# A change to a kernel

A Trainium2 kernel in Tile. Each change is traced through the code before it is run; then its result is given, and at the end why.

## The inputs

From the reference program:

~~~python
D_MODEL = 4096
BATCH = 1
SEQ = 256
DEPTH = 1
A_KDIM = 128
A_VDIM = 128
A_WIDTH = D_MODEL // 2
A_HEADS = A_WIDTH // A_VDIM
A_KWIDTH = A_HEADS * A_KDIM
CHUNK = 64
B_HEAD_DIM = 128
B_WIDTH = D_MODEL // 2
B_HEADS = B_WIDTH // (2 * B_HEAD_DIM)
B_QK_WIDTH = B_HEADS * 2 * B_HEAD_DIM
Q_BLOCK = 128
NORM_EPS = 1e-6
SUBLN_EPS = 1e-5
NEG_INF = -1e30
kernel_name = "hgrn2_diffattn_gated_hybrid"
_drawn_inputs = setup_inputs
def setup_inputs(seed: int = 0) -> dict:
    key = jax.random.key(seed)
    ks = jax.random.split(key, 16)
    n_in = 2 * A_KWIDTH + 2 * A_WIDTH + 2 * B_QK_WIDTH + 2 * B_WIDTH + 2 * D_MODEL
    f32 = jnp.float32
    return {
        "x": jax.random.normal(ks[0], (BATCH, SEQ, D_MODEL), f32),
        "norm_w": 1.0 + 0.02 * jax.random.normal(ks[1], (DEPTH, D_MODEL), f32),
        "w_in": jax.random.normal(ks[2], (DEPTH, D_MODEL, n_in), f32) * D_MODEL ** -0.5,
        "lower_bound_table": 1.0 + 0.1 * jax.random.normal(ks[3], (DEPTH + 1, A_KWIDTH), f32),
        "hgrn_norm_w": 1.0 + 0.02 * jax.random.normal(ks[4], (DEPTH, A_VDIM), f32),
        "lambda_q1": 0.1 * jax.random.normal(ks[5], (DEPTH, B_HEAD_DIM), f32),
        "lambda_k1": 0.1 * jax.random.normal(ks[6], (DEPTH, B_HEAD_DIM), f32),
        "lambda_q2": 0.1 * jax.random.normal(ks[7], (DEPTH, B_HEAD_DIM), f32),
        "lambda_k2": 0.1 * jax.random.normal(ks[8], (DEPTH, B_HEAD_DIM), f32),
        "subln_w": 1.0 + 0.02 * jax.random.normal(ks[9], (DEPTH, 2 * B_HEAD_DIM), f32),
        "w_branch_a": jax.random.normal(ks[10], (DEPTH, A_WIDTH, D_MODEL), f32) * A_WIDTH ** -0.5,
        "w_branch_b": jax.random.normal(ks[11], (DEPTH, B_WIDTH, D_MODEL), f32) * B_WIDTH ** -0.5,
        "w_out": jax.random.normal(ks[12], (DEPTH, D_MODEL, D_MODEL), f32) * D_MODEL ** -0.5,
        "final_w": 1.0 + 0.02 * jax.random.normal(ks[13], (D_MODEL,), f32),
    }
def setup_inputs(seed=0):
    import zlib
    import numpy as np
    out = dict(_drawn_inputs(seed))
    spreads = {}
    factors = {'norm_w': 3.172,
     'hgrn_norm_w': 8.0,
     'lambda_q1': 2.817,
     'lambda_k2': 8.0,
     'subln_w': 8.0,
     'final_w': 2.882}
    for name, (base, spread) in spreads.items():
        noise = np.random.default_rng([zlib.crc32(name.encode()), seed]).standard_normal(out[name].shape)
        drawn = base * np.exp(spread * noise) if base else spread * noise
        out[name] = __import__('jax').numpy.asarray(drawn.astype(out[name].dtype))
    for name, factor in factors.items():
        out[name] = (out[name] * factor).astype(out[name].dtype)
    return out
~~~

## The kernel

This version passes the check below.

~~~python
from collections import deque
from contextlib import ExitStack
import concourse.bass as bass
import concourse.tile as tile
from concourse import mybir
from concourse.masks import make_identity
from concourse._compat import with_exitstack
F32 = mybir.dt.float32
F32R = mybir.dt.float32r
AF = mybir.ActivationFunctionType
ALU = mybir.AluOpType
AX = mybir.AxisListType
PSUM = bass.MemoryType.PSUM
DRAM = bass.MemoryType.DRAM
P = 128
D = 4096
S = 256
KT = D // P
CHUNK = 64
NCH = S // CHUNK
HPG = 4
A_GROUPS = 4
A_HEADS = 16
B_HEADS = 8
BHPG = 2
NORM_EPS = 1e-6
SUBLN_EPS = 1e-5
NEG = -1e30
LAM_INIT = 0.2
SCALE = 128 ** -0.5
PIECE = 2048
LOAD_AHEAD = 3
HALF = PIECE // 2
SPLIT_AHEAD = 5
HEAD = 4
AHEAD = 100
@with_exitstack
def trunk_kernel(ctx, tc, xT, x, nw, w_mix, w_gate, w_branch, w_out, lbt, hnw, lamv, slw, fw, out):
    nc = tc.nc
    act, dve, pool, pe = nc.scalar, nc.vector, nc.gpsimd, nc.tensor
    const = ctx.enter_context(tc.tile_pool(name="const", bufs=1))
    uy = ctx.enter_context(tc.tile_pool(name="uy", bufs=8))
    wraw = ctx.enter_context(tc.tile_pool(name="wraw", bufs=3))
    whi = ctx.enter_context(tc.tile_pool(name="whi", bufs=6))
    wlo = ctx.enter_context(tc.tile_pool(name="wlo", bufs=6))
    sp = ctx.enter_context(tc.tile_pool(name="sp", bufs=7))
    gp = ctx.enter_context(tc.tile_pool(name="gp", bufs=5))
    psb = ctx.enter_context(tc.tile_pool(name="psb", bufs=1, space=PSUM))
    dram = ctx.enter_context(tc.tile_pool(name="dram", bufs=1, space=DRAM))
    def bank(b, names=(0, 1, 2, 3, "P1", "p5", "P6", "P7")):
        return psb.tile([P, 512], F32, name="ps_w", tag=f"b{names.index(b)}")
    def spare(shape, name):
        spare.at += 1
        return psb.tile(shape, F32, name=name, tag=f"b{(6, 7, 4, 5)[spare.at % 4]}")
    spare.at = -1
    def f32(ap):
        return ap.bitcast(F32)
    warm = const.tile([P, 1], F32, name="warm")
    dve.memset(warm, 0.0)
    act.activation(warm, warm, AF.Copy)
    idle = const.tile([P, 512], mybir.dt.bfloat16, name="idle")
    dve.memset(idle, 0.0)
    ps_idle = spare([P, 512], "ps_idle")
    for _ in range(10):
        pe.matmul(ps_idle, idle[:, :P], idle, start=True, stop=True)
    nw_sb = const.tile([P, KT], F32, name="nw_sb")
    pool.dma_start(nw_sb, nw)
    ident = const.tile([P, P], F32, name="ident")
    make_identity(nc, ident)
    ones = const.tile([P, P], F32, name="ones")
    pool.memset(ones, 1.0)
    eps_a = const.tile([P, 1], F32, name="eps_a")
    pool.memset(eps_a, NORM_EPS)
    eps_b = const.tile([P, 1], F32, name="eps_b")
    pool.memset(eps_b, SUBLN_EPS)
    class Stream:
        def __init__(self):
            self.src = []
            self.kind = []
            self.chunks = []
            self.first = []
            self.raw = {}
            self.split = {}
            self.loaded = 0
            self.done = 0
            self.ring = [(whi, wlo)]
            self.at = 0
            self.ahead = SPLIT_AHEAD
        def append(self, src, kind):
            i = len(self.src)
            self.src.append(src)
            self.kind.append(kind)
            self.first.append(len(self.chunks))
            self.chunks.extend((i, c) for c in range(4 if kind == "S" else 2))
        def load_to(self, n):
            while self.loaded < min(n, len(self.src)):
                i = self.loaded
                t = wraw.tile([P, PIECE], F32, name="w", tag="w")
                self.raw[i] = t
                self.loaded += 1
                if i > 1:
                    m = HALF if i < HEAD else PIECE
                    for c in range(0, PIECE, m):
                        self.load_part(i, c, m)
        def load_part(self, i, c, n):
            nc.sync.dma_start(self.raw[i][:, c : c + n], self.src[i][:, c : c + n])
        def tiles(self):
            a, b = self.ring[self.at % len(self.ring)]
            self.at += 1
            hi = a.tile([P, HALF], F32R, name="hi", tag="hi")
            lo = b.tile([P, HALF], F32R, name="lo", tag="lo")
            return hi, lo
        def sums(self, i):
            w = self.raw[i]
            t2 = w[:, 1536:2048]
            dve.tensor_tensor(t2, w[:, 0:512], t2, op=ALU.subtract)
            b = w[:, 512:1536].rearrange("p (a c) -> p a c", a=2)
            dve.tensor_tensor(b, b, t2.unsqueeze(1).to_broadcast([P, 2, 512]), op=ALU.subtract)
        def split_to(self, n):
            while self.done < min(n, len(self.chunks)):
                i, c = self.chunks[self.done]
                self.load_to(i + 1)
                hi, lo = self.tiles()
                with tc.high_priority(AHEAD):
                    o = c * HALF
                    if self.kind[i] == "S":
                        if c == 0:
                            w = self.raw[i]
                            dve.tensor_tensor(w[:, 0:512], w[:, 0:512], w[:, 512:1024], op=ALU.add)
                        if c == 2:
                            self.sums(i)
                        o = (1024, 0, 1536, 512)[c]
                    t = self.raw[i][:, o:]
                    w = 512 if c == 2 else HALF
                    m = HALF // 2 if i < HEAD // 2 else w
                    for k in range(0, w, m):
                        act.activation(hi[:, k : k + m], t[:, k : k + m], AF.Copy)
                        dve.tensor_tensor(lo[:, k : k + m], t[:, k : k + m], f32(hi[:, k : k + m]), op=ALU.subtract)
                if c == (3 if self.kind[i] == "S" else 1):
                    del self.raw[i]
                self.split[self.done] = (hi, lo)
                self.done += 1
        def take(self, i):
            for n in range(self.first[i], self.first[i] + (4 if self.kind[i] == "S" else 2)):
                self.split_to(n + self.ahead)
                yield self.split.pop(n)
    stream = Stream()
    u = [uy.tile([P, 4, 2, S], F32R, name="u", tag="uy") for _ in range(8)]
    def load_x(c, t, k=0, n=4, q=nc.sync):
        q.dma_start(t[:, k : k + n], xT[:, 4 * c + k : 4 * c + k + n, :])
    def split_u(c, t, ut, ks=range(4)):
        for k in ks:
            kt = 4 * c + k
            act.activation(ut[:, k, 0, :], t[:, k, :], AF.Copy, scale=nw_sb[:, kt : kt + 1])
            dve.scalar_tensor_tensor(
                ut[:, k, 1, :], t[:, k, :], nw_sb[:, kt : kt + 1], f32(ut[:, k, 0, :]),
                op0=ALU.mult, op1=ALU.subtract,
            )
    rstd = const.tile([P, 2], F32, name="rstd")
    rstd_bc = const.tile([P, S], F32, name="rstd_bc")
    ssq_x = const.tile([P, 2, 4], F32, name="ssq_x")
    def x_square(i, t):
        r, c = i // 4, i % 4
        nc.sync.dma_start(t, x[r * P : (r + 1) * P, c * 1024 : (c + 1) * 1024])
        act.activation(t, t, AF.Square, accum_out=ssq_x[:, r, c : c + 1])
    def x_rstd():
        ms = const.tile([P, 2], F32, name="ms")
        dve.tensor_reduce(ms, ssq_x, axis=AX.X, op=ALU.add)
        act.activation(ms, ms, AF.Sqrt, scale=1.0 / D, bias=eps_a)
        dve.reciprocal(rstd, ms)
        for t in range(2):
            dve.tensor_scalar(rstd_bc[:, t * P : (t + 1) * P], ident, rstd[:, t : t + 1], None, op0=ALU.mult)
    def x_rstd_bc():
        ps = spare([P, 512], "ps_r")
        pe.matmul(ps[:, :S], ones, rstd_bc, start=True, stop=True)
        act.activation(rstd_bc, ps[:, :S], AF.Copy)
    todo = deque()
    def later(f, pe_=False):
        todo.append((f, pe_))
    def step(n):
        for _ in range(2):
            if not todo or (todo[0][1] and n not in OPEN):
                return
            f, pe_ = todo.popleft()
            if f is not None:
                f()
            if not pe_:
                return
    OPEN = (14, 15, 0, 1, 2)
    plan = []
    def add(srcs, fn, kinds, post=None):
        for n, s in enumerate(srcs):
            stream.append(s, kinds[n])
            plan.append((n, fn, post))
    def run(upto):
        for i in range(run.at, upto):
            n, fn, post = plan[i]
            stream.load_to(i + LOAD_AHEAD)
            for c, (hi, lo) in enumerate(stream.take(i)):
                fn(n, c, hi, lo)
            if post:
                post(n)
            step(n)
        run.at = upto
    run.at = 0
    ORDER = ((0, 1), ("p5", "P1"), ("P6",), ("P7", 2))
    def block(t, n):
        return 2 * t + n
    def wide_unit(srcs, kinds, pf, sf, bank, final, post=None, tail=1, kt0=0, pre=None):
        last = len(srcs) - 1
        left = {}
        for kind in kinds:
            for b in (("P1", "p5", "P6", "P7", 0, 1, 2) if kind == "S" else (0, 0, 1, 1, 2, 2, 3, 3)):
                left[b] = left.get(b, 0) + 3
        mixed = "S" in kinds
        ps, sb, held, todo_b = {}, {}, {}, []
        def mm(b, uh, ul, wh, wl):
            if b not in ps:
                ps[b] = bank(b)
                first = True
            else:
                first = False
            for a, w in ((uh, wh), (uh, wl), (ul, wh)):
                left[b] -= 1
                pe.matmul(ps[b], a, w, start=first, stop=left[b] == 0)
                first = False
            if left[b] == 0:
                todo_b.append(b)
                with tc.high_priority(AHEAD):
                    flush()
        def flush():
            while True:
                for b in todo_b:
                    if b in (0, 1, 2, 3) and mixed and ("c", b) not in sb:
                        continue
                    break
                else:
                    return
                todo_b.remove(b)
                evict(b)
        def evict(b):
            if b in (0, 1, 2, 3):
                final(b // 2, b % 2, ps[b], sb.get(("c", b)))
                return
            t = sb[b] = gp.tile([P, 512], F32, name="ut", tag="gt")
            if b == "P1":
                act.activation(t, ps[b], AF.Copy)
                sb["c", 0] = t
            elif b == "p5":
                act.activation(t, ps[b], AF.Copy)
            elif b == "P6":
                dve.tensor_tensor(t, ps[b], sb["P1"], op=ALU.add)
            else:
                dve.tensor_tensor(t, ps[b], sb["P6"], op=ALU.add)
                sb["c", 2] = t
                dve.tensor_tensor(sb["P6"], sb["p5"], sb["P6"], op=ALU.subtract)
                sb["c", 1] = sb["P6"]
                dve.tensor_tensor(sb["p5"], sb["p5"], t, op=ALU.subtract)
                sb["c", 3] = sb["p5"]
        def plain(n, c, hi, lo, blocks):
            kt = kt0 + 2 * n + c
            for t, m in blocks:
                o = 512 * (m if c else 1 - m)
                uh, ul = (pf[kt // 4][:, kt % 4, a, t * P : (t + 1) * P] for a in range(2))
                mm(block(t, m), uh, ul, hi[:, o : o + 512], lo[:, o : o + 512])
        def fn(n, c, hi, lo):
            if pre and c == 0:
                pre(n)
            if kinds[n] == "S":
                for i, b in enumerate(ORDER[c]):
                    t = {"P1": (0, 0), 0: (0, 1), 2: (1, 1)}.get(b)
                    if t:
                        kt = kt0 + 2 * n + t[1]
                        uh, ul = (pf[kt // 4][:, kt % 4, a, t[0] * P : (t[0] + 1) * P] for a in range(2))
                    else:
                        s = {"p5": 0, "P6": 1, "P7": 2, 1: 3}[b]
                        uh, ul = (sf[kt0 // 2 + n][:, s, a, :] for a in range(2))
                    mm(b, uh, ul, hi[:, i * 512 : (i + 1) * 512], lo[:, i * 512 : (i + 1) * 512])
                return
            if n <= last - tail:
                plain(n, c, hi, lo, [(t, m if c else 1 - m) for t in range(2) for m in range(2)])
                return
            held[n, c] = hi, lo
            if n < last or c == 0:
                return
            for blocks in ([[(t, 1 - m)] for t in range(2) for m in range(2)] if tail == 1
                           else [[(0, 0), (0, 1)], [(1, 0)], [(1, 1)]]):
                for (k, c2), w in held.items():
                    plain(k, c2, *w, blocks)
        add(srcs, fn, kinds, post)
    PLAIN = ["P"] * 16
    def mix(n, s):
        return ["S" if i in s else "P" for i in range(n)]
    def gate_unit(q, kinds, sf, bank, post=None):
        def final(t, n, ps, g):
            if g is None:
                g = gp.tile([P, 512], F32, name="gt", tag="gt")
                act.activation(g, ps, AF.Sigmoid)
            else:
                dve.tensor_tensor(g, ps, g, op=ALU.add)
                act.activation(g, g, AF.Sigmoid)
            pool.dma_start(g_dram[2 * q + n][t], g)
        wide_unit([w_gate[q, n] for n in range(16)], kinds, u, sf, bank, final, post)
    def s_form(f):
        s = gp.tile([P, 4, P], F32, name="s", tag="gt")
        a11, a21, a12, a22 = (f[:, k, t * P : (t + 1) * P] for k in range(2) for t in range(2))
        dve.tensor_tensor(s[:, 0], a21, a22, op=ALU.add)
        dve.tensor_tensor(s[:, 1], s[:, 0], a11, op=ALU.subtract)
        dve.tensor_tensor(s[:, 2], a21, a11, op=ALU.subtract)
        dve.tensor_tensor(s[:, 3], a12, s[:, 1], op=ALU.subtract)
        t = s_pool().tile([P, 4, 2, P], F32R, name="sf", tag="sf")
        act.activation(t[:, :, 0, :], s, AF.Copy)
        dve.tensor_tensor(t[:, :, 1, :], s, f32(t[:, :, 0, :]), op=ALU.subtract)
        return t
    def p_form(ut, k, f):
        act.activation(ut[:, k : k + 2, 0, :], f, AF.Copy)
        dve.tensor_tensor(ut[:, k : k + 2, 1, :], f, f32(ut[:, k : k + 2, 0, :]), op=ALU.subtract)
    def joined(n):
        f = gp.tile([P, 2, S], F32, name="f", tag="gt")
        t, k = u[n // 2], 2 * (n % 2)
        dve.tensor_tensor(f, f32(t[:, k : k + 2, 0, :]), f32(t[:, k : k + 2, 1, :]), op=ALU.add)
        return f
    lb = const.tile([P, A_HEADS], F32, name="lb")
    oml = const.tile([P, A_HEADS], F32, name="oml")
    hnw_sb = const.tile([P, 1], F32, name="hnw_sb")
    slw_sb = const.tile([P, 2], F32, name="slw_sb")
    nlam = const.tile([P, 1], F32, name="nlam")
    cmask = const.tile([P, S], F32, name="cmask")
    o_dram = [dram.tile([P, 4, S], F32, name=f"o_dram{g}") for g in range(8)]
    g_dram = [[dram.tile([P, 512], F32, name=f"g_dram{b}_{t}") for t in range(2)] for b in range(16)]
    def tables():
        t2 = const.tile([P, 2, A_HEADS], F32, name="t2")
        nc.sync.dma_start(t2, lbt)
        nc.sync.dma_start(hnw_sb, hnw)
        nc.sync.dma_start(slw_sb, slw)
        lv = const.tile([P, 4], F32, name="lv")
        nc.sync.dma_start(lv, lamv)
        mxt = const.tile([P, A_HEADS], F32, name="mxt")
        dve.tensor_tensor(mxt, t2[:, 0, :], t2[:, 1, :], op=ALU.max)
        for r in range(2):
            dve.tensor_tensor(t2[:, r, :], t2[:, r, :], mxt, op=ALU.subtract)
        act.activation(t2, t2, AF.Exp)
        dve.tensor_tensor(mxt, t2[:, 0, :], t2[:, 1, :], op=ALU.add)
        dve.reciprocal(mxt, mxt)
        dve.tensor_tensor(lb, t2[:, 0, :], mxt, op=ALU.mult)
        dve.tensor_scalar(oml, lb, -1.0, 1.0, op0=ALU.mult, op1=ALU.add)
        pr = const.tile([P, 2], F32, name="pr")
        dve.tensor_tensor(pr, lv[:, 0:2], lv[:, 2:4], op=ALU.mult)
        ps = spare([P, 512], "ps_l")
        pe.matmul(ps[:, 0:2], ones, pr, start=True, stop=True)
        act.activation(pr, ps[:, 0:2], AF.Exp)
        dve.tensor_tensor(nlam, pr[:, 1:2], pr[:, 0:1], op=ALU.subtract)
        dve.tensor_scalar(nlam, nlam, LAM_INIT, None, op0=ALU.subtract)
        dve.tensor_scalar(slw_sb, slw_sb, 1.0 - LAM_INIT, None, op0=ALU.mult)
        pool.memset(cmask, 1.0)
        pool.memset(cmask.rearrange("p (c s) -> p c s", s=CHUNK)[:, :, 0:1], 0.0)
    SPLIT = (4, 6, 7, 9, 10, 12, 13)
    SPLIT_G = (2, 4, 6, 7, 9, 10, 12, 13, 14)
    us = {}
    s_pools = [sp]
    def s_pool():
        s_pool.at += 1
        return s_pools[s_pool.at % len(s_pools)]
    s_pool.at = -1
    def u_norm(n):
        f = joined(n)
        dve.tensor_tensor(f, f, rstd_bc.unsqueeze(1).to_broadcast([P, 2, S]), op=ALU.mult)
        p_form(u[n // 2], 2 * (n % 2), f)
    def u_sums(which):
        def f(n):
            if n in which:
                us[n] = s_form(joined(n))
        return f
    def more_sums(n):
        if n == 0:
            s_pools[:] = [sp2]
        if n in SPLIT_G and n not in SPLIT:
            us[n] = s_form(joined(n))
    SPLIT_B = (3, 5)
    oh, ol, os = [], {}, {}
    def o_load(n):
        t = ol[n] = gp.tile([P, 2, S], F32, name="ol", tag="gt")
        nc.sync.dma_start(t, o_dram[n // 2][:, 2 * (n % 2) : 2 * (n % 2) + 2])
    def o_split(n):
        if n % 2 == 0:
            oh.append(uy.tile([P, 4, 2, S], F32R, name="oh", tag="uy"))
        f = ol.pop(n)
        p_form(oh[n // 2], 2 * (n % 2), f)
        if n % 8 in SPLIT_B:
            os[n] = s_form(f)
    def o_next(n):
        if n == 0:
            s_pools[:] = [sp]
        if n % 2:
            o_load(n - 1)
            o_load(n)
        if n > 1 and n % 2 == 0:
            o_split(n - 2)
            o_split(n - 1)
    def o_end():
        o_split(14)
        o_split(15)
    y, ys, yl = [], {}, {}
    y_dram = [dram.tile([P, 4, S], F32, name=f"y_dram{b}") for b in range(8)]
    def y_load(n):
        t = yl[n] = gp.tile([P, 2, S], F32, name="yl", tag="gt")
        pool.dma_start(t, y_dram[n // 2][:, 2 * (n % 2) : 2 * (n % 2) + 2])
    def y_split(n):
        if n % 2 == 0:
            y.append(uy.tile([P, 4, 2, S], F32R, name="y", tag="uy"))
        f = yl.pop(n)
        p_form(y[n // 2], 2 * (n % 2), f)
        if n in Y_SPLIT:
            ys[n] = s_form(f)
    Y_SPLIT = (0, 2, 4, 6, 8, 10, 12)
    def y_next(n):
        if n > 0:
            y_split(n - 1)
        y_load(n)
    def branch_unit(q):
        rows, g, merge = {}, {}, []
        def g_load(br):
            for n in range(2):
                for t in range(2):
                    gl = g[t, n] = op.tile([P, 512], F32, name="gl", tag=("fw", "xr")[n], bufs=2)
                    nc.sync.dma_start(gl, g_dram[8 * br + 2 * q + n][t])
        def gated(t, n, ps, c, dst):
            if c is not None:
                dve.tensor_tensor(c, ps, c, op=ALU.add)
                ps = c
            dve.tensor_tensor(dst, ps, g[t, n], op=ALU.mult)
        def a_final(t, n, ps, c):
            if n == 1:
                r = sp2.tile([P, 2, 512], F32, name="rows", tag="sf")
                rows[t, 0], rows[t, 1] = r[:, 0], r[:, 1]
            gated(t, n, ps, c, rows[t, n])
        def b_final(t, n, ps, c):
            gated(t, n, ps, c, g[t, n])
            merge.append((t, n))
            if len(merge) == 4:
                later(add_rows)
                for i in merge:
                    later(lambda i=i: turn(*i), True)
        def add_rows():
            for i in merge:
                dve.tensor_tensor(rows[i], rows[i], g[i], op=ALU.add)
        def turn(t, n):
            ps = spare([P, 4, P], "ps_y")
            for j in range(4):
                pe.transpose(ps[:, j], rows[t, n][:, j * P : (j + 1) * P], ident)
            yt = gp.tile([P, 4, P], F32, name="yt", tag="gt")
            act.activation(yt, ps, AF.Copy)
            pool.dma_start(y_dram[2 * q + n][:, :, t * P : (t + 1) * P], yt)
        def post(n):
            if n == 0:
                g_load(0)
                if q == 0:
                    o_end()
        def post_b(n):
            if n == 0:
                g_load(1)
            if q == 3:
                if n == 0:
                    s_pools[:] = [sp]
                    s_pool.at = -1
                y_next(n)
        wide_unit([w_branch[0, q, n] for n in range(8)], mix(8, SPLIT_B), oh, os, bank, a_final, post)
        wide_unit([w_branch[1, q, n] for n in range(8)], mix(8, SPLIT_B), oh, os, bank, b_final, post_b, kt0=16)
    ssq = const.tile([P, 2, 8], F32, name="ssq_h")
    before = const.tile([P, 2], F32, name="before")
    h_dram = [dram.tile([P, 2, 2, 512], F32, name=f"h_dram{b}") for b in range(3)]
    hb = {}
    last_rows = {}
    def out_rows(t, fwt):
        r = op.tile([P, 1], F32, name="r_h", tag="r_h", bufs=2)
        act.activation(r, ssq[:, t, 7:8], AF.Sqrt, scale=1.0 / D, bias=before[:, t : t + 1])
        dve.reciprocal(r, r)
        q = 0
        for n in (1, 0):
            hs = last_rows[t, n]
            dve.scalar_tensor_tensor(hs, hs, r, fwt[n], op0=ALU.mult, op1=ALU.mult)
            (nc.sync, act)[n].dma_start(out[t * P : (t + 1) * P, 3072 + 512 * n : 3584 + 512 * n], hs)
            hs = hb[1 - n][:, t * 1024 : (t + 1) * 1024]
            act.activation(hs, hs, AF.Copy, scale=r)
            nc.sync.dma_start(out[t * P : (t + 1) * P, 1024 * (1 - n) : 1024 * (2 - n)], hs)
        hs = hb[2][:, t * 1024 : (t + 1) * 1024]
        dve.tensor_scalar(hs, hs, r, None, op0=ALU.mult)
        act.dma_start(out[t * P : (t + 1) * P, 2048:3072], hs)
    def out_unit(q):
        xr, fwt = {}, {}
        def io():
            for m in range(2):
                b = 2 * q + m
                c = slice(b * 512, (b + 1) * 512)
                fwt[m] = op.tile([P, 512], F32, name="fwt", tag="fw", bufs=2)
                pool.dma_start(fwt[m], fw[None, c].to_broadcast([P, 512]))
        def io_x(t):
            for m in range(2):
                b = 2 * q + m
                xr[t, m] = op.tile([P, 512], F32, name="xr", tag="xr", bufs=2)
                nc.sync.dma_start(xr[t, m], x[t * P : (t + 1) * P, b * 512 : (b + 1) * 512])
        def final(t, n, ps, tile_):
            b = 2 * q + n
            xt = xr.pop((t, n))
            dve.tensor_tensor(tile_, ps, tile_, op=ALU.add)
            dve.tensor_tensor(tile_, tile_, xt, op=ALU.add)
            act.activation(xt, tile_, AF.Square, accum_out=ssq[:, t, b : b + 1])
            if q < 3:
                dve.tensor_tensor(tile_, tile_, fwt[n], op=ALU.mult)
                pool.dma_start(h_dram[q][:, t, n], tile_)
            else:
                last_rows[t, n] = tile_
                if n == 0:
                    dve.scalar_tensor_tensor(before[:, t : t + 1], ssq[:, t, 6:7], 1.0 / D, before[:, t : t + 1],
                                             op0=ALU.mult, op1=ALU.add)
                else:
                    out_rows(t, fwt)
            if t == 0 and not xr:
                io_x(1)
        def post(n):
            if n == 10:
                io()
                io_x(0)
            if q == 0:
                if n == 0:
                    y_split(7)
                if n < 4:
                    y_load(8 + n)
                if 0 < n < 5:
                    y_split(7 + n)
                if 6 <= n < 10:
                    y_load(6 + n)
                if 6 < n < 11:
                    y_split(5 + n)
            if q == 3:
                if n in (2, 4, 6):
                    i = n // 2 - 1
                    hb[i] = uy.tile([P, 2048], F32, name="hb", tag="uy")
                    pool.dma_start(hb[i], h_dram[i].rearrange("p t n c -> p (t n c)"))
                if n == 9:
                    dve.tensor_reduce(before, ssq[:, :, 0:6], axis=AX.X, op=ALU.add)
                    dve.tensor_scalar(before, before, 1.0 / D, NORM_EPS, op0=ALU.mult, op1=ALU.add)
        kinds = mix(16, Y_SPLIT if q else Y_SPLIT[4:])
        wide_unit([w_out[q, n] for n in range(16)], kinds, y, ys, bank, final, post, 3 if q == 3 else 1)
    def declare_rest():
        gate_unit(1, mix(16, SPLIT), us, bank, post=more_sums)
        for q in range(2, 7):
            gate_unit(q, mix(16, SPLIT_G), us, bank)
        gate_unit(7, PLAIN, None, bank, post=o_next)
        for q in range(4):
            branch_unit(q)
        for q in range(4):
            out_unit(q)
    with tc.tile_pool(name="tmp", bufs=1) as tmp:
        dist = tmp.tile([P, S], F32, name="dist")
        def big(tag):
            return tmp.tile([P, 4, S], F32, name=tag, tag=tag)
        def fl(t):
            return t.rearrange("p a s -> p (a s)")
        def rows(t):
            return fl(t).rearrange("p (t c) -> p t c", t=2)
        def finish(T, seg, eps, scale, slot):
            n = 1024 // seg
            o, ss, g = T["o"], T["ss"], T["g"]
            def stats():
                act.activation(ss, ss, AF.Sqrt, scale=1.0 / seg, bias=eps)
                dve.reciprocal(ss, ss)
            def gate():
                sg = big("s2")
                act.activation(fl(sg), fl(g), AF.Sigmoid)
                dve.tensor_tensor(fl(sg), fl(sg), fl(g), op=ALU.mult)
                T["silu"] = sg
            def apply():
                for i in range(n):
                    c = slice(i * seg, (i + 1) * seg)
                    dve.scalar_tensor_tensor(fl(o)[:, c], fl(o)[:, c], ss[:, i : i + 1], fl(T["silu"])[:, c],
                                             op0=ALU.mult, op1=ALU.mult)
            def turn():
                oT = big("s1")
                for tb in range(2):
                    ps = spare([P, 4, P], "ps_t")
                    for j in range(4):
                        pe.transpose(ps[:, j], rows(o)[:, tb, j * P : (j + 1) * P], ident)
                    c = slice(tb * P, (tb + 1) * P)
                    if len(scale) == 1:
                        act.activation(oT[:, :, c], ps, AF.Copy, scale=scale[0])
                    else:
                        for i in range(2):
                            act.activation(oT[:, i::2, c], ps[:, i::2], AF.Copy, scale=scale[i])
                pool.dma_start(o_dram[slot], oT)
            later(stats)
            later(gate)
            later(apply)
            later(turn, True)
        unit = iter(range(16))
        def mixer_unit(final, pre=None, turned=None):
            m = next(unit)
            kinds = PLAIN if m < 3 else mix(16, SPLIT)
            post = (None, u_norm, u_sums(SPLIT))[m] if m < 3 else None
            scale = m < 2
            def fin(t, n, ps, tile_):
                dst = final(t, n, tile_)
                if tile_ is not None:
                    dve.tensor_tensor(dst, ps, tile_, op=ALU.add)
                elif scale:
                    act.activation(dst, ps, AF.Copy, scale=rstd[:, t : t + 1])
                else:
                    act.activation(dst, ps, AF.Copy)
                if turned:
                    later(lambda: turned(t, n, dst), True)
            wide_unit([w_mix[m, n] for n in range(16)], kinds, u, us, bank, fin, post, pre=pre)
        def channel_rows(t, n, tile_):
            return gp.tile([P, 512], F32, name="pr", tag="gt") if tile_ is None else tile_
        def transposed(r):
            ps = spare([P, 4, P], "ps_q")
            for j in range(4):
                pe.transpose(ps[:, j], r[:, j * P : (j + 1) * P], ident)
            return ps
        def rows_unit(T, then):
            def final(t, n, tile_):
                if "gv"[n] not in T:
                    T["gv"[n]] = big("gv"[n])
                if t == 1 and n == 0:
                    for f in then:
                        later(*f)
                return rows(T["gv"[n]])[:, t]
            mixer_unit(final)
        def hgrn_group(g):
            T = {}
            heads = slice(g * HPG, (g + 1) * HPG)
            def chunks(t):
                return t.rearrange("p h (c s) -> p h c s", s=CHUNK)
            def turned(t, n, r):
                c = slice(t * P, (t + 1) * P)
                if "z" not in T:
                    T["z"], T["q"], T["sg"] = big("z"), big("q"), big("s1")
                ps = transposed(r)
                if n == 0:
                    act.activation(T["sg"][:, :, c], ps, AF.Sigmoid)
                    act.activation(T["z"][:, :, c], ps, AF.Sigmoid, scale=-1.0)
                else:
                    act.activation(T["q"][:, :, c], ps, AF.Copy)
                if (t, n) == (1, 0):
                    for f in (s1b, s1c, s1d, s2):
                        later(f)
                    for tb in range(3):
                        later(score(tb), True)
            def s1b():
                z, sg = T["z"], T["sg"]
                b = big("s2")
                for h in range(HPG):
                    H = g * HPG + h
                    act.activation(z[:, h], z[:, h], AF.Copy, scale=oml[:, H : H + 1])
                    act.activation(sg[:, h], sg[:, h], AF.Ln, scale=oml[:, H : H + 1], bias=lb[:, H : H + 1])
                    dve.tensor_tensor_scan(b[:, h], cmask, sg[:, h], 0.0, op0=ALU.mult, op1=ALU.add)
                T["b"] = b
            def s1c():
                b, b4, sg = T["b"], chunks(T["b"]), T["sg"]
                bl = tmp.tile([P, HPG, NCH, 1], F32, name="bl", tag="bl")
                dec = tmp.tile([P, HPG, NCH, 1], F32, name="dec", tag="dec")
                dve.tensor_copy(bl, b4[:, :, :, CHUNK - 1 : CHUNK])
                act.activation(dec, bl, AF.Exp)
                dve.tensor_tensor(b4[:, :, 0::2], b4[:, :, 0::2], bl[:, :, 0::2].to_broadcast([P, HPG, 2, CHUNK]), op=ALU.subtract)
                act.activation(fl(sg), fl(b), AF.Exp, scale=-1.0)
                act.activation(fl(b), fl(b), AF.Exp)
                T["dec"] = dec
            def s1d():
                dve.tensor_tensor(T["z"], T["z"], T["sg"], op=ALU.mult)
            def s2():
                qm, km, dec = T["q"], T["z"], T["dec"]
                dve.tensor_tensor(qm, qm, T["b"], op=ALU.mult)
                x = fl(T["b"]).rearrange("p (x h c) -> p x h c", x=2, h=HPG)
                dve.tensor_tensor(x[:, 0], km[:, :, 0:P], dec[:, :, 1].to_broadcast([P, HPG, P]), op=ALU.mult)
                dve.tensor_tensor(x[:, 1], qm[:, :, P:S], dec[:, :, 2].to_broadcast([P, HPG, P]), op=ALU.mult)
                T["x"] = x
            def score(tb):
                def f():
                    if tb == 0:
                        s = fl(big("s1")).rearrange("p (t h c) -> p t h c", t=2, h=HPG)
                        T["sc"] = s[:, 0], s[:, 1], T["x"][:, 0]
                    sc = T["sc"][tb]
                    c = slice(tb * P, (tb + 1) * P)
                    k, q = (T["x"][:, 0], T["x"][:, 1]) if tb == 2 else (T["z"][:, :, c], T["q"][:, :, c])
                    ps = spare([P, HPG, P], "ps_sc")
                    for h in range(HPG):
                        pe.matmul(ps[:, h], k[:, h], q[:, h], start=True, stop=True)
                    act.activation(sc, ps, AF.Copy)
                    if tb < 2:
                        pool.affine_select(sc, sc, pattern=[[0, HPG], [1, P]], base=0,
                                           channel_multiplier=-1, compare_op=ALU.is_ge, fill=0.0)
                return f
            def pv(tb):
                def f():
                    if tb == 0:
                        T["o"] = big("z")
                        T["ss"] = tmp.tile([P, 1024 // P], F32, name="ss", tag="ss", bufs=2)
                    sc, v = T["sc"], rows(T["v"])
                    ps = spare([P, HPG, P], "ps_o")
                    for h in range(HPG):
                        c = slice(h * P, (h + 1) * P)
                        pe.matmul(ps[:, h], sc[tb][:, h], v[:, tb, c], start=True, stop=(tb == 0))
                        if tb:
                            pe.matmul(ps[:, h], sc[2][:, h], v[:, 0, c], start=False, stop=True)
                    pf = ps.rearrange("p h c -> p (h c)")
                    o = rows(T["o"])[:, tb]
                    for h in range(HPG):
                        i = tb * HPG + h
                        act.activation(o[:, h * P : (h + 1) * P], ps[:, h], AF.Square, accum_out=T["ss"][:, i : i + 1])
                    act.activation(o, pf, AF.Copy)
                return f
            def end():
                finish(T, P, eps_a, [hnw_sb[:, 0:1]], g)
            def pre(n):
                c = (n + 1) // 2
                if n % 2 and c < 8:
                    if c < 6:
                        xt[c + 2] = big(XTAG[(c + 2) % 4])
                        load_x(c + 2, xt[c + 2])
                    split_u(c, xt.pop(c), u[c])
            mixer_unit(channel_rows, pre if g == 0 else None, turned)
            if g == 0:
                stream.load_to(2)
                load_x(0, xt[0], 0, 1)
                stream.load_part(0, 0, 512)
                stream.load_part(0, 512, 512)
                load_x(0, xt[0], 1, 1)
                stream.load_part(0, 1024, 1024)
                load_x(0, xt[0], 2, 2)
                for k in range(2):
                    stream.load_part(1, 1024 * k, 1024)
                load_x(1, xt[1])
                load_x(2, xt[2])
                split_u(0, xt.pop(0), u[0])
            rows_unit(T, [(pv(0), True), (pv(1), True), (end,)])
        def attn_group(g):
            T = {}
            def turned(t, n, r):
                if "q" not in T:
                    T["q"], T["k"] = big("q"), big("z")
                act.activation(T["qk"[n]][:, :, t * P : (t + 1) * P], transposed(r), AF.Copy)
                if (t, n) == (1, 0):
                    for f in (soft(0), soft(1), transp(0), transp(1)):
                        later(f, True)
            def soft(hh):
                def f():
                    H = g * BHPG + hh
                    q, k = T["q"], T["k"]
                    bias = tmp.tile([P, S], F32, name="bias", tag="bias")
                    slope = 2.0 ** (-8.0 * (H + 1.0) / B_HEADS)
                    dve.tensor_scalar(bias, dist, -slope, None, op0=ALU.mult)
                    pool.affine_select(bias[:, P:S], bias[:, P:S], pattern=[[-1, P]], base=0,
                                       channel_multiplier=1, compare_op=ALU.is_ge, fill=NEG)
                    ee = fl(big(("s1", "s2")[hh]))
                    e0 = ee[:, :256].rearrange("p (i s) -> p i s", i=2)
                    e1 = ee[:, 256:768].rearrange("p (i s) -> p i s", i=2)
                    for qb, e in ((0, e0), (1, e1)):
                        n = P * (qb + 1)
                        ps = spare([P, 512], "ps_s2")
                        p3 = ps[:, : 2 * n].rearrange("p (i s) -> p i s", i=2)
                        for i in range(2):
                            pe.matmul(p3[:, i], q[:, 2 * hh + i, qb * P : (qb + 1) * P], k[:, 2 * hh + i, 0:n],
                                      start=True, stop=True)
                        bb = bias[:, S - n : S]
                        for i in range(2):
                            dve.scalar_tensor_tensor(e[:, i], p3[:, i], SCALE, bb, op0=ALU.mult, op1=ALU.add)
                        nm = tmp.tile([P, 2], F32, name="nm", tag="nm", bufs=4)
                        sm = tmp.tile([P, 2], F32, name="sm", tag="sm", bufs=4)
                        dve.tensor_reduce(nm, e, axis=AX.X, op=ALU.max, negate=True)
                        for i in range(2):
                            act.activation(e[:, i], e[:, i], AF.Exp, bias=nm[:, i : i + 1], accum_out=sm[:, i : i + 1])
                        dve.reciprocal(sm, sm)
                        dve.tensor_tensor(sm[:, 1:2], sm[:, 1:2], nlam, op=ALU.mult)
                        dve.tensor_scalar(e[:, 1], e[:, 1], sm[:, 1:2], None, op0=ALU.mult)
                        dve.scalar_tensor_tensor(e[:, 0], e[:, 0], sm[:, 0:1], e[:, 1], op0=ALU.mult, op1=ALU.add)
                    T["e", hh] = (e0, e1)
                return f
            def transp(hh):
                def f():
                    e0, e1 = T["e", hh]
                    ps = spare([P, 512], "ps_at")
                    pe.transpose(ps[:, 0:P], e0[:, 0, :], ident)
                    pe.transpose(ps[:, P:S], e1[:, 0, 0:P], ident)
                    pe.transpose(ps[:, S : S + P], e1[:, 0, P:S], ident)
                    if hh == 0:
                        T["aq"] = fl(big("q"))
                    aT = T["aq"][:, hh * 384 : (hh + 1) * 384]
                    act.activation(aT, ps[:, : 3 * P], AF.Copy)
                    T["aT", hh] = aT
                return f
            def pv(hh):
                def f():
                    if hh == 0:
                        T["o"] = big("z")
                        T["ss"] = tmp.tile([P, 1024 // 256], F32, name="ss", tag="ss", bufs=2)
                    aT, v = T["aT", hh], rows(T["v"])
                    c = slice(hh * 256, (hh + 1) * 256)
                    ps = spare([P, 2, 256], "ps_pv")
                    pe.matmul(ps[:, 0], aT[:, 0:P], v[:, 0, c], start=True, stop=True)
                    pe.matmul(ps[:, 1], aT[:, P:S], v[:, 0, c], start=True, stop=False)
                    pe.matmul(ps[:, 1], aT[:, S : S + P], v[:, 1, c], start=False, stop=True)
                    o = rows(T["o"])[:, :, c]
                    for t in range(2):
                        i = 2 * t + hh
                        act.activation(o[:, t], ps[:, t], AF.Square, accum_out=T["ss"][:, i : i + 1])
                    act.activation(o, ps, AF.Copy)
                return f
            def end():
                finish(T, 256, eps_b, [slw_sb[:, 0:1], slw_sb[:, 1:2]], 4 + g)
            mixer_unit(channel_rows, turned=turned)
            rows_unit(T, [(pv(0), True), (pv(1), True), (end,)])
        pool.iota(dist, pattern=[[-1, S]], base=P, channel_multiplier=1, allow_small_or_imprecise_dtypes=True)
        XTAG = ("g", "v", "s1", "s2")
        xt = {c: big(XTAG[c]) for c in range(3)}
        for f in [None, None, tables, None] + [lambda i=i: x_square(i, big("zq"[i % 2])) for i in range(8)] + [x_rstd]:
            later(f)
        later(x_rstd_bc, True)
        for g in range(A_GROUPS):
            hgrn_group(g)
        for g in range(4):
            attn_group(g)
        gate_unit(0, mix(16, SPLIT), us, bank)
        end_of_mixers = len(plan)
        declare_rest()
        run(end_of_mixers)
        while todo:
            f, _ = todo.popleft()
            if f is not None:
                f()
    whi2 = ctx.enter_context(tc.tile_pool(name="whi2", bufs=1))
    wlo2 = ctx.enter_context(tc.tile_pool(name="wlo2", bufs=1))
    sp2 = ctx.enter_context(tc.tile_pool(name="sp2", bufs=3))
    op = ctx.enter_context(tc.tile_pool(name="op", bufs=2))
    stream.ring = [(whi, wlo)] * 6 + [(whi2, wlo2)]
    stream.at = 0
    stream.ahead = 5
    run(len(plan))
_OUT = (S, D)
def _wide(w):
    k, n = w.shape
    w = w.reshape(k // 256, 2, P, n // 1024, 2, 512).transpose(3, 0, 2, 1, 4, 5).reshape(n // 1024, k // 256, P, 4, 512)
    return w[:, :, :, [1, 0, 2, 3]].reshape(n // 1024, k // 256, P, PIECE)
def kernel(x, norm_w, w_in, lower_bound_table, hgrn_norm_w, lambda_q1, lambda_k1,
           lambda_q2, lambda_k2, subln_w, w_branch_a, w_branch_b, w_out, final_w):
    import numpy as np
    import concourse.bacc as bacc
    from concourse.bass_utils import run_bass_kernel_spmd
    a = {n: np.asarray(v) for n, v in dict(
        x=x, norm_w=norm_w, w_in=w_in, lbt=lower_bound_table, hnw=hgrn_norm_w, lq1=lambda_q1, lk1=lambda_k1,
        lq2=lambda_q2, lk2=lambda_k2, slw=subln_w, wa=w_branch_a, wb=w_branch_b, wo=w_out, fw=final_w).items()}
    w = a["w_in"][0]
    c = [0, 2048, 4096, 6144, 8192, 10240, 12288, 14336, 16384, 20480, 24576]
    aq, af, ai, ag, bq, bk, bv, bg, ga, gb = (w[:, c[i] : c[i + 1]] for i in range(10))
    mix = []
    for pairs in (((af, aq), (ag, ai)), ((bq, bk), (bg, bv))):
        for g in range(4):
            mix += [[t[:, g * 512 : (g + 1) * 512] for t in p] for p in pairs]
    ins = {
        "xT": a["x"][0].T.reshape(KT, P, S).transpose(1, 0, 2),
        "x": a["x"][0],
        "nw": a["norm_w"][0].reshape(KT, P).T,
        "w_mix": np.concatenate([_wide(np.concatenate(t, axis=1)) for t in mix]),
        "w_gate": np.concatenate([_wide(ga), _wide(gb)]),
        "w_branch": np.stack([_wide(a["wa"][0]), _wide(a["wb"][0])]),
        "w_out": _wide(a["wo"][0]),
        "lbt": a["lbt"].reshape(2, A_HEADS, P).transpose(2, 0, 1),
        "hnw": a["hnw"].reshape(P, 1),
        "lamv": np.concatenate([a[n] for n in ("lq1", "lq2", "lk1", "lk2")]).T,
        "slw": a["slw"].reshape(2, P).T,
        "fw": a["fw"],
    }
    ins = {n: np.ascontiguousarray(v) for n, v in ins.items()}
    nc = bacc.Bacc("TRN2", target_bir_lowering=False, num_devices=1)
    aps = [nc.dram_tensor(f"in_{n}", v.shape, mybir.dt.from_np(v.dtype), kind="ExternalInput").ap() for n, v in ins.items()]
    o = nc.dram_tensor("out_0", _OUT, F32, kind="ExternalOutput").ap()
    with tile.TileContext(nc) as tc:
        trunk_kernel(tc, *aps, o)
    r = run_bass_kernel_spmd(nc, [{f"in_{n}": v for n, v in ins.items()}], core_ids=[0])
    return r.results[0]["out_0"].reshape(1, S, D)
~~~

## The check

Each version is built for the chip and then run in the instruction-level simulator with its race detector on. The run must end, and the outputs must be finite and agree with the reference within bounds. A version can fail by a data race, a semaphore race, a deadlock, NaN or inf, wrong values, a read of memory that it has not written, or a refusal by the build. The simulator fills memory that was never written with NaN and refuses most reads of bytes that still belong to an earlier tile. Tile gives a tile its slot at its first write; tiles of one tag take their slots in the order in which the code first writes them, while other ready work may be reordered; a deadlock over slots is found when the kernel is built. The race detector takes semaphore waits and drains, with what follows from them, as order. Queue order serves between TensorE's matmuls and transposes, except in the row-tile case below; on another engine it does not order a compute instruction's write after an earlier compute instruction's read, whatever the distance. It also counts as data races, when nothing orders them, two engines on one PSUM bank and 32-partition quadrant, reads included; two matmuls from different row tiles of one tiling mode into one bank and quadrant; and two Pool instructions in which different Q7 cores both read or both write the same 16 partitions, the cores being counted from each operand's start partition. A wait on an engine's compute instruction covers its earlier compute instructions. Most reads of SBUF or PSUM bytes last written under another tensor's name are refused, padding included.

## Change 1, to the kernel above

~~~diff
--- before.py
+++ after.py
@@ -43,7 +43,7 @@
     wraw = ctx.enter_context(tc.tile_pool(name="wraw", bufs=3))
     whi = ctx.enter_context(tc.tile_pool(name="whi", bufs=6))
     wlo = ctx.enter_context(tc.tile_pool(name="wlo", bufs=6))
-    sp = ctx.enter_context(tc.tile_pool(name="sp", bufs=7))
+    sp = ctx.enter_context(tc.tile_pool(name="sp", bufs=6))
     gp = ctx.enter_context(tc.tile_pool(name="gp", bufs=5))
     psb = ctx.enter_context(tc.tile_pool(name="psb", bufs=1, space=PSUM))
     dram = ctx.enter_context(tc.tile_pool(name="dram", bufs=1, space=DRAM))
@@ -354,8 +354,8 @@
         dve.tensor_scalar(slw_sb, slw_sb, 1.0 - LAM_INIT, None, op0=ALU.mult)
         pool.memset(cmask, 1.0)
         pool.memset(cmask.rearrange("p (c s) -> p c s", s=CHUNK)[:, :, 0:1], 0.0)
-    SPLIT = (4, 6, 7, 9, 10, 12, 13)
-    SPLIT_G = (2, 4, 6, 7, 9, 10, 12, 13, 14)
+    SPLIT = (3, 5, 7, 9, 11, 13)
+    SPLIT_G = (1, 3, 5, 6, 7, 9, 11, 13, 14)
     us = {}
     s_pools = [sp]
     def s_pool():
~~~

### Trace

1. The diff has two hunks.
 - Pool `sp`: `bufs` goes from 7 to 6. Its tag is "sf", and each `[P, 4, 2, P]` F32R tile takes 4096 bytes per partition.
 - `SPLIT` goes from 7 entries to 6 (3,5,7,9,11,13). `SPLIT_G` keeps 9 entries, now (1,3,5,6,7,9,11,13,14). These set the "S" kinds, the `us` tiles, the stream chunk counts, and when banks b4 to b7 (P1, p5, P6, P7) open. Pool `sp2` (`bufs=3`) is touched through `more_sums`.

2. Do the `us` tiles fit? In mixer unit 2, `u_sums(SPLIT)` runs `us[n] = s_form(joined(n))` while `s_pools = [sp]`. That gives six first writes, n = 3,5,7,9,11,13, into six slots. Unit 2 is PLAIN, so the first read is in unit 3. It fits exactly.

3. Do the extra gate sums fit? In gate unit 1, `more_sums(0)` sets `s_pools[:] = [sp2]`. The entries in `SPLIT_G` but not in `SPLIT` are 1, 6 and 14, which makes three tiles in three slots (the old lists gave 2 and 14). Gate 1 itself uses `mix(16, SPLIT)`, so `us[1]` is first read in gate 2. It fits.

4. Does an earlier first "S" index collide with the spare banks? `spare` rotates over b6, b7, b4, b5. PE work in `step` runs only for n in (14, 15, 0, 1, 2). With `SPLIT` the wide banks open at n=3 and the last is filled at n=13; step(2) precedes 3 and step(14) follows 13. `SPLIT_G` opens at n=1, but only in gates 2 to 6. By then `while todo:` has drained the queue, and nothing calls `later` before `b_final`. No bank is held across a spare request.

5. Are the counts and forms consistent? `left` adds 3 per block from `kinds`, and `fn` consumes the same `kinds`. Every S entry has four chunks. n=15 stays plain, so `tail=1` holds back only a P entry. `s_form` accepts any n. `_wide` orders every 256-row piece alike, so an S entry may sit at any index. The values stay an exact rearrangement.

6. `os` tiles: gate 7 sets `s_pools[:] = [sp]` at n=0. `o_split` makes `os[n]` for `n % 8 in (3, 5)`, so 3, 5, 11 and 13: four tiles. The six `us` tiles in `sp` have their last read in gate 6, since gate 7 is PLAIN. Four of six slots are used. The branch `rows` tiles come from `sp2`, two per q, after `us[1]`, `us[6]` and `us[14]` are done. This also fits.

7. `ys` tiles: `Y_SPLIT = (0, 2, 4, 6, 8, 10, 12)` is unchanged, seven entries. `post_b` at q=3, n=0 sets `s_pools[:] = [sp]`, and nothing resets it afterwards. `y_split` runs as follows.
 - Branch q=3: `ys[0]` at n=1, `ys[2]` at n=3, `ys[4]` at n=5, `ys[6]` at n=7. The four `os` tiles fall free with that unit's matmuls.
 - Out unit 0: `y_split(7 + n)` gives `ys[8]` at n=1 and `ys[10]` at n=3. `y_split(5 + n)` gives `ys[12]` at n=7.

8. When do these slots come back? Unit 0 uses `Y_SPLIT[4:]`, but units 1 to 3 use `Y_SPLIT if q`, so `sf[kt0 // 2 + n]` reads every one of `ys[0]` to `ys[12]` up to unit 3. At `ys[12]`, six tiles (0,2,4,6,8,10) fill all six slots, and each has its last reader in out unit 3. The seventh tile needs one of those releases.

9. Could unit 3's matmuls run first? Unit 0 at n=12 reads `ys[12]` for its blocks and adds into banks with `bufs=1`. `left[b]` for b0 reaches zero only after these matmuls. Unit 1's tile on tag b0 needs unit 0's evicted, and unit 3's comes later still. So `ys[12]` waits for a slot held until unit 3, unit 3 waits for unit 0's banks, and unit 0 waits for `ys[12]`. The cycle is closed on every schedule. With 7 slots the seventh tile had its own place.

10. Remaining places: `sp` shrinks by 4096 bytes, so space only falls. `more_sums(1)` takes two `gp` tiles that are freed as soon as `s_form` finishes. Neither adds a fault.

11. Weighing: the changed split lists hold up, and the `sp` count matches `SPLIT` but not the seven `Y_SPLIT` tiles. The expected first failure is a slot deadlock on tag "sf" of `sp`, found when the kernel is built and certain on any order.

Verdict before the run: it deadlocks (chance of passing: 3 in 100).

### Result

The version deadlocked.

~~~text
DeadlockException: Deadlock detected!
Tile xr_19884 (needed by I-19885, InstDMACopy from kernel.py::501) is waiting for a slot of tag 'xr' (without tag= or offset=, a tile's tag is its name) of pool 'op' (bufs=2); all of that tag's slots are held by xr_19690, xr_19692.
Tile fwt_20338 (needed by I-20339, InstDMACopy from kernel.py::496) is waiting for a slot of tag 'fw' of pool 'op' (bufs=2); all of that tag's slots are held by fwt_19686, fwt_19688.
Tile sf_19554 (needed by I-19555, InstActivation from kernel.py::312) is waiting for a slot of tag 'sf' (without tag= or offset=, a tile's tag is its name) of pool 'sp' (bufs=6); all of that tag's slots are held by sf_18894, sf_18991, sf_19093, sf_19186, sf_19297, sf_19398.
Tile hi_19767 (needed by I-19769, InstActivation from kernel.py::137) is waiting for a slot of tag 'hi' (without tag= or offset=, a tile's tag is its name) of pool 'whi2' (bufs=1); all of that tag's slots are held by hi_19668.
Tile hi_19783 (needed by I-19785, InstActivation from kernel.py::137) is waiting for a slot of tag 'hi' (without tag= or offset=, a tile's tag is its name) of pool 'whi' (bufs=6); all of that tag's slots are held by hi_19676, hi_19698, hi_19716, hi_19734, hi_19744, hi_19758.
Tile w_19850 (needed by I-19851, InstDMACopy from kernel.py::106) is waiting for a slot of tag 'w' (without tag= or offset=, a tile's tag is its name) of pool 'wraw' (bufs=3); all of that tag's slots are held by w_19732, w_19781, w_19815.
If the tiles on a line above must be live at the same time, raise bufs= for their tag or give some of them another tag.
  line 875, in kernel: with tile.TileContext(nc) as tc:
~~~

## Trying a fix

Steps 7 to 9 found this fault. The message's tile sf_19554 is `ys[12]`, and the six holders, sf_18894 to sf_19398, are `ys[0]` to `ys[10]` in pool `sp` with bufs=6. A repair can let the persistent `ys` tiles fit six slots, keeping the smaller pool.

~~~diff
--- before.py
+++ after.py
@@ -413,5 +413,5 @@
         if n in Y_SPLIT:
             ys[n] = s_form(f)
-    Y_SPLIT = (0, 2, 4, 6, 8, 10, 12)
+    Y_SPLIT = (0, 2, 4, 6, 8, 10)
     def y_next(n):
         if n > 0:
~~~

Six `ys` tiles fit six slots once the four `os` tiles retire. Kinds, `left` and the stream chunks follow `Y_SPLIT`, so piece 12 becomes an ordinary plain piece. The new risk is `gp`: unit 0 now evicts P1, p5, P6 and P7 at n=10, while `yl[15]` may still live. That makes exactly five tiles in five slots, and `y_split(15)` waits for none of them. Later values stay an exact rearrangement. Chance of passing: 90 in 100.

The patched version passed the check.

The run confirms that six `ys` tiles fit the six slots, and the new `SPLIT` and `SPLIT_G` lists pass with it; the patched version was not run on a chip. The patch cures the fault and keeps the whole change. It gives up the S form of piece 12 in all four out units, 24 matmuls in each unit where there were 21. Another place to mend is `bufs=7` for `sp`, at 4096 bytes per partition, which takes back the first hunk of the change.

## Why change 1 failed

The rule that decides the case is that a tile keeps its slot until its last use, so a tag needs as many slots as it has tiles live at once. It comes from the code, where the reads stand in `fn` of the out units, and from the deadlock that the build reported. Before the change, `bufs=7` in `sp` matched the seven entries of `Y_SPLIT`.

On a chip. The build stops while the instructions are being ordered, so no program exists and nothing reaches a chip.

The trace in hindsight. The forecast of a slot deadlock was right, and steps 7 to 9 decided it. The tiles `ys[8]`, `ys[10]` and `ys[12]` are made at out unit 0's n=1, 3 and 7. The six `us` tiles, the three `sp2` tiles (1, 6, 14) and the four `os` tiles (3, 5, 11, 13) recount as stated. The patched version bears out what the trace says of the new `SPLIT` and `SPLIT_G` lists, which it keeps.

To carry over. When a pool loses a slot because one list of its users was shortened, count every other phase that draws on the same pool and tag, here `Y_SPLIT` through `s_pools`, including how long each tile is still read.
